# A change to a kernel

A Trainium2 kernel in Tile. Each change is traced through the code before it is run; then its result is given, and at the end why.

## The inputs

From the reference program:

~~~python
D_MODEL = 1024
BATCH = 1
SEQ = 512
DEPTH = 2
N_HEADS = 8
N_KV_HEADS = 2
HEAD_DIM = 64
ATTN_WIDTH = N_HEADS * HEAD_DIM
KV_WIDTH = N_KV_HEADS * HEAD_DIM
WINDOW = 128
BLOCK = 128
ROPE_DIM = HEAD_DIM // 4
ROPE_THETA = 500000.0
CONV_WIDTH = D_MODEL - ATTN_WIDTH
CONV_K = 3
MIX_WIDTH = ATTN_WIDTH + CONV_WIDTH
IN_WIDTH = ATTN_WIDTH + 2 * KV_WIDTH + 3 * CONV_WIDTH
SPLITS = (ATTN_WIDTH, ATTN_WIDTH + KV_WIDTH, ATTN_WIDTH + 2 * KV_WIDTH,
          ATTN_WIDTH + 2 * KV_WIDTH + CONV_WIDTH, ATTN_WIDTH + 2 * KV_WIDTH + 2 * CONV_WIDTH)
N_EXPERT_GROUPS = 4
EXPERTS_PER_GROUP = 8
N_EXPERTS = N_EXPERT_GROUPS * EXPERTS_PER_GROUP
TOP_K = 2
D_EXPERT = 512
MOE_BLOCK = 256
EPS = 1e-6
NEG_INF = -1e30
kernel_name = "hymba_style_hybrid_encoder"
_drawn_inputs = setup_inputs
def setup_inputs(seed: int = 0) -> dict:
    key = jax.random.key(seed)
    ks = jax.random.split(key, 17)
    f32 = jnp.float32
    nrm = lambda k, shape, scale: jax.random.normal(k, shape, f32) * scale
    res_scale = (2.0 * DEPTH) ** -0.5
    return {
        "x": nrm(ks[0], (BATCH, SEQ, D_MODEL), 1.0),
        "norm_mix": 1.0 + nrm(ks[1], (DEPTH, D_MODEL), 0.02),
        "w_in": nrm(ks[2], (DEPTH, D_MODEL, IN_WIDTH), D_MODEL ** -0.5),
        "attn_sink": nrm(ks[3], (DEPTH, N_HEADS), 0.5),
        "conv_w": nrm(ks[4], (DEPTH, CONV_K, CONV_WIDTH), CONV_K ** -0.5),
        "norm_attn_out": 1.0 + nrm(ks[5], (DEPTH, ATTN_WIDTH), 0.02),
        "norm_conv_out": 1.0 + nrm(ks[6], (DEPTH, CONV_WIDTH), 0.02),
        "w_out": nrm(ks[7], (DEPTH, MIX_WIDTH, D_MODEL), MIX_WIDTH ** -0.5 * res_scale),
        "norm_ffn": 1.0 + nrm(ks[8], (DEPTH, D_MODEL), 0.02),
        "w_router_group": nrm(ks[9], (DEPTH, D_MODEL, N_EXPERT_GROUPS), D_MODEL ** -0.5),
        "b_router_group": nrm(ks[10], (DEPTH, N_EXPERT_GROUPS), 0.01),
        "w_router_expert": nrm(ks[11], (DEPTH, D_MODEL, N_EXPERTS), D_MODEL ** -0.5),
        "b_router_expert": nrm(ks[12], (DEPTH, N_EXPERTS), 0.01),
        "w_expert_gate": nrm(ks[13], (DEPTH, N_EXPERTS, D_MODEL, D_EXPERT), D_MODEL ** -0.5),
        "w_expert_up": nrm(ks[14], (DEPTH, N_EXPERTS, D_MODEL, D_EXPERT), D_MODEL ** -0.5),
        "w_expert_down": nrm(ks[15], (DEPTH, N_EXPERTS, D_EXPERT, D_MODEL), D_EXPERT ** -0.5 * res_scale),
        "norm_final": 1.0 + nrm(ks[16], (D_MODEL,), 0.02),
    }
def setup_inputs(seed=0):
    import zlib
    import numpy as np
    out = dict(_drawn_inputs(seed))
    spreads = {}
    factors = {'attn_sink': 8.0,
     'norm_attn_out': 3.4,
     'norm_conv_out': 3.776,
     'norm_ffn': 2.805,
     'b_router_group': 5.68,
     'b_router_expert': 5.755,
     'norm_final': 2.864}
    for name, (base, spread) in spreads.items():
        noise = np.random.default_rng([zlib.crc32(name.encode()), seed]).standard_normal(out[name].shape)
        drawn = base * np.exp(spread * noise) if base else spread * noise
        out[name] = __import__('jax').numpy.asarray(drawn.astype(out[name].dtype))
    for name, factor in factors.items():
        out[name] = (out[name] * factor).astype(out[name].dtype)
    return out
~~~

## The kernel

This version passes the check below.

~~~python
from contextlib import ExitStack
import numpy as np
import concourse.bass as bass
import concourse.tile as tile
from concourse import mybir
from concourse._compat import with_exitstack
F32 = mybir.dt.float32
F32R = mybir.dt.float32r
BF16 = mybir.dt.bfloat16
I32 = mybir.dt.int32
AF = mybir.ActivationFunctionType
OP = mybir.AluOpType
AX = mybir.AxisListType
P = 128
D = 1024
S = 512
NT = S // P
ND = D // P
DEPTH = 2
H = 8
HD = 64
E = 32
G = 4
EG = 8
DE = 512
NEG = -1e30
EPS = 1e-6
ROPE = 16
HALF = 8
FAR = 65536.0
STATIC = 3
BLOCKS = [
    [(0, 64), (1, 64)],
    [(2, 64), (19, 32), (20, 32)],
    [(7, 64), (8, 64)],
    [(21, 32), (22, 32), (23, 32), (24, 32)],
    [(9, 64), (10, 64)],
    [(3, 128)],
    [(4, 96), (25, 32)],
    [(11, 64), (12, 64)],
    [(5, 96), (26, 32)],
    [(13, 64), (14, 64)],
    [(6, 96), (27, 32)],
    [(15, 64), (16, 64)],
    [(28, 32), (29, 32), (30, 32), (31, 32)],
    [(17, 64), (18, 64)],
]
NBLK = len(BLOCKS)
GROUPS = [[0]] + [[b, b + 1] for b in range(1, NBLK - 1, 2)] + [[NBLK - 1]]
GROUP_OF = [g for g, bs in enumerate(GROUPS) for _ in bs]
RANK, BASE, SLOTS, OFF, FIRST = [], [], [], [], []
for _b, _blk in enumerate(BLOCKS):
    FIRST.append(len(RANK))
    _o = 0
    for _r, _c in _blk:
        RANK.append(_r)
        BASE.append(_b * P + _o)
        SLOTS.append(_c)
        OFF.append(_o)
        _o += _c
    assert _o == P
assert sorted(RANK) == list(range(E)) and min(SLOTS) == 32 and RANK[:STATIC] == list(range(STATIC))
MAXB = 32
def tiles_of(off, n):
    out = []
    while n:
        w = 128 if n >= 128 else 64 if n >= 64 else 32
        out.append((off, w))
        off, n = off + w, n - w
    return out
_cols = {}
_n = 0
for _name, _w in (("id", P), ("tri", P), ("iota", S), ("tok", NT), ("base", 1), ("slots", 1), ("order", 1), ("below", E + 1),
                  ("force", E), ("first", E), ("rev", G), ("rank", 4)):
    _cols[_name] = (_n, _n + _w)
    _n += _w
C_N = _n
M_N = 2 * S + 3 * P + P
def shape_constants():
    c = np.zeros((P, C_N), np.float32)
    def put(name, v):
        a, b = _cols[name]
        c[:len(v), a:b] = v
    ones = np.ones((P, 1), np.float32)
    put("id", np.eye(P))
    put("tri", np.arange(P)[:, None] < np.arange(P)[None, :])
    put("iota", ones * np.arange(S)[None, :])
    put("tok", np.arange(P)[:, None] + P * np.arange(NT)[None, :] + 1)
    for name, v in (("base", BASE), ("slots", SLOTS), ("order", np.arange(E))):
        put(name, np.array(v)[:, None])
    put("below", np.arange(E)[:, None] < np.arange(E + 1)[None, :])
    force = (E - 1 - np.arange(E)).astype(np.float32)
    force[:STATIC] = 2.0 ** (21 - np.arange(STATIC))
    put("force", ones * force[None, :])
    put("first", np.eye(E)[:1].T * np.ones((1, E)))
    put("rev", ones * (G - np.arange(G))[None, :])
    a, _ = _cols["rank"]
    c[:E, a] = RANK
    c[:E, a + 1] = force
    c[:E, a + 2] = SLOTS
    m = np.zeros((P, M_N), np.float32)
    pos = np.arange(S, dtype=np.float32)
    inv = np.float32(500000.0) ** (-np.arange(0, ROPE, 2, dtype=np.float32) / np.float32(ROPE))
    ang = pos[:, None] * inv[None, :].astype(np.float32)
    cos, sin = np.cos(ang).astype(np.float32), np.sin(ang).astype(np.float32)
    m[:, :S] = 1.0
    for b in (0, HD):
        for d in range(HALF):
            m[b + d, 2 * S + 3 * P + b + d + HALF] = 1.0
            m[b + d + HALF, 2 * S + 3 * P + b + d] = -1.0
            for r in (b + d, b + d + HALF):
                m[r, :S] = cos[:, d]
                m[r, S:2 * S] = sin[:, d]
    qi, kj = np.arange(P)[:, None], np.arange(3 * P)[None, :]
    m[:, 2 * S:2 * S + 3 * P] = np.where(np.abs(kj - P - qi) <= P, 0.0, NEG)
    return np.concatenate([c, m], axis=1)
HEAD = "c0 c1 n0 c2 n1 t0 c3 n2 t1 n3 t2 w0 t3 w1"
R_ATT, R_CNV, R_W, R_F, R_L = 0, 4, 8, 20, 28
N4 = 34
N2 = 6
KEEP_MIX, KEEP_OUT, KEEP_ROUTE, KEEP_FIRST, KEEP_MOE = 19, 17, 4, 4, 8
class Engine:
    def __init__(self, tc, engine):
        self.tc, self.engine, self.pinned = tc, engine, False
    def __getattr__(self, name):
        fn = getattr(self.engine, name)
        return (lambda *args, **kw: self.tc.keep_in_program_order(fn(*args, **kw))) if self.pinned else fn
@with_exitstack
def trunk(ctx, tc, x_d, norm_mix, w_in, attn_sink, conv_w, norm_attn_out, norm_conv_out, w_out,
          norm_ffn, w_rg, b_rg, w_re, b_re, w_gate, w_up, w_down, norm_final, consts, out, overflow=True):
    nc = tc.nc
    V, A, T, GP = (Engine(tc, e) for e in (nc.vector, nc.scalar, nc.tensor, nc.gpsimd))
    ctx.enter_context(tc.manual_schedule(engines={mybir.EngineType.SP}))
    fix = ctx.enter_context(tc.tile_pool(name="fix", bufs=1))
    t4p = ctx.enter_context(tc.tile_pool(name="t4", bufs=N4))
    t2p = ctx.enter_context(tc.tile_pool(name="t2", bufs=N2))
    smp = ctx.enter_context(tc.tile_pool(name="sm", bufs=1))
    psp = ctx.enter_context(tc.tile_pool(name="ps", bufs=2, space=bass.MemoryType.PSUM))
    def t4(shape, dt=F32):
        return t4p.tile(list(shape), dt, name="t4", tag="t4")
    def t2(shape, dt=F32):
        return t2p.tile(list(shape), dt, name="t2", tag="t2")
    def ps(tag, shape=(P, 512)):
        return psp.tile(list(shape), F32, name=tag, tag=tag, bufs=1 if tag in "DF" else 2)
    def small(name, shape, dt=F32, bufs=1):
        return smp.tile(list(shape), dt, name=name, tag=name, bufs=bufs)
    def f(ap):
        return ap.bitcast(F32)
    todo = []
    live = {}
    mem = {"held": 0, "keep": KEEP_MIX, "routed": -1}
    expert_of = {}
    def rows(w, n):
        return w.rearrange("(k p) c -> p k c", p=P)
    def load(key, shape, src, gate=-1):
        todo.append((key, shape, src, gate))
    FT = [("k", 4), ("v", 5), (("q", 0), 0)]
    for c in range(4):
        FT += [(("u", c), 14 + c), (("c", c), 10 + c), (("b", c), 6 + c)]
        if c < 3:
            FT.append((("q", c + 1), c + 1))
    for l in range(DEPTH):
        load(("gm", l), (P, D), norm_mix[l][None, :].broadcast_to([P, D]))
        for n, (_, c) in enumerate(FT):
            load(("in", l, n), (P, ND, P), rows(w_in[l][:, c * P:(c + 1) * P], ND))
            if n == 0:
                load(("rope", l), (P, 2, S), consts[:, C_N:C_N + 2 * S].rearrange("p (a b) -> p a b", a=2))
                load(("mask", l), (P, 4 * P), consts[:, C_N + 2 * S:C_N + M_N])
        for kh in (1, 0):
            for n in range(2):
                for kk in range(2):
                    k0 = kh * 512 + kk * 256
                    load(("out", l, kh, n, kk), (P, 2, 512), rows(w_out[l][k0:k0 + 256, n * 512:(n + 1) * 512], 2))
        load(("gf", l), (P, D), norm_ffn[l][None, :].broadcast_to([P, D]))
        for blk in range(NBLK):
            os = range(FIRST[blk], FIRST[blk] + len(BLOCKS[blk]))
            part = [(kq, nm, w, o) for kq in range(4) for nm, w in (("g", w_gate), ("u", w_up)) for o in os]
            if blk:
                part.sort(key=lambda p: p[3] >= STATIC)
            for kq, nm, w, o in part:
                load((nm, l, o, kq), (P, 2, DE), (w, l, o, kq * 256, kq * 256 + 256), l if o >= STATIC else -1)
            for kq in range(4):
                for o in os:
                    load(("d", l, o, kq), (P, D), (w_down, l, o, kq * P, kq * P + P), l if o >= STATIC else -1)
    load(("gz",), (P, D), norm_final[None, :].broadcast_to([P, D]))
    todo.reverse()
    def expert(l, o):
        if (l, o) not in expert_of:
            expert_of[l, o] = nc.values_load(
                perm[l][o:o + 1, 0:1], engines=[mybir.EngineType.SP], min_val=0, max_val=E - 1,
                skip_runtime_bounds_check_because="a permutation of the experts' numbers")
        return expert_of[l, o]
    perm = {}
    def pump(most=10 ** 6):
        while most and todo and mem["held"] < N4 - mem["keep"] and todo[-1][3] <= mem["routed"]:
            key, shape, src, _ = todo.pop()
            if isinstance(src, tuple):
                w, l, o, k0, k1 = src
                if o < STATIC:
                    src = w[l, o][k0:k1]
                else:
                    src = w[l][bass.ds(expert(l, o), 1), k0:k1, :].rearrange("o p f -> (o p) f")
                if len(shape) == 3:
                    src = rows(src, shape[1])
            t = t4(shape)
            nc.sync.dma_start(t, src)
            live[key] = t
            mem["held"] += 1
            most -= 1
    def keep(n):
        mem["keep"] = n
        pump()
    def done(key):
        del live[key]
        mem["held"] -= 1
        pump()
    x = fix.tile([P, NT, D], F32, name="x")
    cst = fix.tile([P, C_N], F32, name="cst")
    npar = DEPTH * R_L
    par = t2([npar, P])
    sink = fix.tile([P, DEPTH, H], F32, name="sink")
    rb = fix.tile([P, DEPTH, G + E], F32, name="rb")
    wr = fix.tile([P, DEPTH, ND, G + E], F32, name="wr")
    def load_x(t):
        nc.sync.dma_start(x[:, t], x_d[0, t * P:(t + 1) * P, :])
    load_x(0)
    pump(1)
    nc.sync.dma_start(cst[:, :P], consts[:, :P])
    for t in range(1, NT):
        load_x(t)
    pump(6)
    nc.sync.dma_start(cst[:, P:], consts[:, P:C_N])
    for l in range(DEPTH):
        b = l * R_L
        for src, o, n in ((norm_attn_out, R_ATT, 4), (norm_conv_out, R_CNV, 4), (norm_ffn, R_F, ND)):
            nc.sync.dma_start(par[b + o:b + o + n, :], src[l].rearrange("(r p) -> r p", p=P))
        nc.sync.dma_start(par[b + R_W:b + R_W + 12, :], conv_w[l].rearrange("t (r p) -> (t r) p", p=P))
    nc.sync.dma_start(sink, attn_sink[None].broadcast_to([P, DEPTH, H]))
    pump(6)
    nc.sync.dma_start(rb[:, :, :G], b_rg[None].broadcast_to([P, DEPTH, G]))
    nc.sync.dma_start(rb[:, :, G:], b_re[None].broadcast_to([P, DEPTH, E]))
    for l in range(DEPTH):
        nc.sync.dma_start(wr[:, l, :, :G], w_rg[l].rearrange("(k p) e -> p k e", p=P))
        nc.sync.dma_start(wr[:, l, :, G:], w_re[l].rearrange("(k p) e -> p k e", p=P))
    pump()
    def C(name):
        a, b = _cols[name]
        return cst[:, a:b]
    ident, iota = C("id"), C("iota")
    onesf = fix.tile([P, 2], F32, name="onesf")
    V.memset(onesf, 1.0)
    onesb = fix.tile([P, P], BF16, name="onesb")
    V.memset(onesb, 1.0)
    manyb = fix.tile([P, E], BF16, name="manyb")
    V.memset(manyb, float(E))
    mhalf = fix.tile([P, 8], F32, name="mhalf")
    V.memset(mhalf, -0.5)
    trib = fix.tile([P, P], BF16, name="trib")
    prm = fix.tile([P, npar], F32, name="prm")
    def pin(*engines):
        for e in (V, A, T, GP):
            e.pinned = e in engines
    def late_parameters():
        pin(V, T)
        V.tensor_copy(trib, C("tri"))
        pp = ps("F", (P, P))
        T.transpose(pp[:, :npar], par, ident[:npar, :npar])
        V.tensor_copy(prm, pp[:, :npar])
        pin()
    def router_weights():
        for l in range(DEPTH):
            pin(V)
            V.tensor_tensor(wr[:, l], wr[:, l], prm[:, l * R_L + R_F:l * R_L + R_F + ND, None].to_broadcast([P, ND, G + E]),
                            op=OP.mult)
            pin()
    def transpose4(dst, srcs):
        for n, s in enumerate(srcs):
            T.transpose(dst[:, n * P:(n + 1) * P], s, ident)
    def rstd_of(ss, n, width):
        o = small("rstd", [P, 4], bufs=8)
        GP.tensor_scalar(o[:, :n], ss, 1.0 / width, EPS, op0=OP.mult, op1=OP.add)
        GP.tensor_tensor(o[:, :n], o[:, :n], mhalf[:, :n], op=OP.pow)
        return o
    def row_rstd(t):
        ss = small("ss", [P, 1], bufs=4)
        junk = t2([P, D], BF16)
        A.activation(junk, x[:, t], AF.Square, accum_out=ss)
        return rstd_of(ss, 1, D)
    def split(src, scale, hi, lo):
        if scale is None:
            A.activation(hi, src, AF.Copy)
            V.tensor_sub(lo, src, f(hi))
        else:
            A.activation(hi, src, AF.Copy, scale=scale)
            V.scalar_tensor_tensor(lo, src, scale, f(hi), op0=OP.mult, op1=OP.subtract)
    def halves(shape):
        return [[fix.tile(shape, F32R, name=f"{m}{n}", tag=f"{m}{n}") for n in range(2)] for m in ("hi", "lo")]
    wsp = {}
    def wsplit(l, n):
        hi, lo = t4([P, ND, P], F32R), t4([P, ND, P], F32R)
        split(live["in", l, n], None, hi, lo)
        wsp[n] = (hi, lo)
        done(("in", l, n))
    def mixer(l, before):
        b0 = l * R_L
        g_att, g_cnv = prm[:, b0 + R_ATT:b0 + R_ATT + 4], prm[:, b0 + R_CNV:b0 + R_CNV + 4]
        cw = prm[:, b0 + R_W:b0 + R_W + 12].rearrange("p (t c) -> p t c", t=3)
        hhi, hlo = halves([P, 4, S])
        pin(V, A, T)
        rs, hs = {}, {}
        def stage(what, t):
            if what == "c":
                before(t)
                rs[t] = row_rstd(t)
            elif what == "n":
                hs[t] = t4([P, D])
                V.scalar_tensor_tensor(hs[t], x[:, t], rs[t][:, 0:1], live["gm", l], op0=OP.mult, op1=OP.mult)
            elif what == "w":
                wsplit(l, t)
            else:
                h = hs.pop(t)
                for kh in range(2):
                    p = ps("B")
                    transpose4(p, [h[:, (kh * 4 + k) * P:(kh * 4 + k + 1) * P] for k in range(4)])
                    s = (slice(None), slice(None), slice(t * P, (t + 1) * P))
                    split(p.rearrange("p (k t) -> p k t", k=4), None, hhi[kh][s], hlo[kh][s])
        for what in HEAD.split():
            stage(what[0], int(what[1]))
        done(("gm", l))
        pin()
        rope, mask = live["rope", l], live["mask", l]
        cos, sin, rot = rope[:, 0], rope[:, 1], mask[:, 3 * P:4 * P]
        st, q, vt = {}, {}, t2([P, NT, P])
        kzt = [t4([P, 2, S]) for _ in range(2)]
        kz = {(g, hf): kzt[g][:, hf] for g in range(2) for hf in range(2)}
        qt = {}
        yc = [t4([P, 2, S]) for _ in range(2)]
        ya = [t4([P, 2, S]) for _ in range(2)]
        SM, PT, Y = {}, {}, {}
        def proj(n, p, k0, k1):
            hi, lo = wsp[n]
            for k in range(k0, k1):
                a, b = hhi[k // 4][:, k % 4], hlo[k // 4][:, k % 4]
                T.matmul(p, hi[:, k], a, start=k == 0, stop=False)
                T.matmul(p, hi[:, k], b, start=False, stop=False)
                T.matmul(p, lo[:, k], a, start=False, stop=k == ND - 1)
        def roped(p, scale):
            a, b = t2([P, S]), t2([P, S])
            A.activation(a, p, AF.Copy, scale=scale)
            w = ps("A")
            T.matmul(w, rot, a, start=True, stop=True)
            GP.tensor_mul(a, a, cos)
            V.tensor_mul(b, w, sin)
            return a, b
        def take(what, p):
            if what == "k":
                a, b = roped(p, 1.0)
                V.tensor_add(a, a, b)
                for g in range(2):
                    for hf in range(2):
                        z = kz[g, hf]
                        GP.memset(z[(1 - hf) * HD:(2 - hf) * HD], 0.0)
                        GP.tensor_copy(z[hf * HD:(hf + 1) * HD], a[g * HD:(g + 1) * HD])
            elif what == "v":
                a = t2([P, S])
                A.activation(a, p, AF.Copy)
                w = ps("A", (P, S))
                transpose4(w, [a[:, t * P:(t + 1) * P] for t in range(NT)])
                A.activation(vt, w.rearrange("p (t c) -> p t c", t=NT), AF.Copy)
            elif what[0] == "q":
                a, b = roped(p, HD ** -0.5)
                j = what[1]
                if j % 2 == 0:
                    qt[j // 2] = t4([P, 2, S])
                q[j] = qt[j // 2][:, j % 2]
                V.tensor_add(q[j], a, b)
            elif what[0] == "u":
                st["u"] = t2([P, S])
                A.activation(st["u"], p, AF.Copy)
            elif what[0] == "c":
                cu = t4([P, S + 2])
                GP.memset(cu[:, 0:1], 0.0)
                GP.memset(cu[:, S + 1:S + 2], 0.0)
                c, v = what[1], st["u"]
                V.tensor_mul(cu[:, 1:S + 1], p, v)
                A.activation(v, cu[:, 1:S + 1], AF.Copy, scale=cw[:, 1, c:c + 1])
                V.scalar_tensor_tensor(v, cu[:, 0:S], cw[:, 0, c:c + 1], v, op0=OP.mult, op1=OP.add)
                V.scalar_tensor_tensor(v, cu[:, 2:S + 2], cw[:, 2, c:c + 1], v, op0=OP.mult, op1=OP.add)
            else:
                c = what[1]
                V.tensor_mul(yc[c // 2][:, c % 2], p, st["u"])
                sums("c", c, yc[c // 2][:, c % 2])
        ssp = ps("F", (P, 2, NT))
        def sums(half, c, y):
            sq = t2([P, S])
            A.activation(sq, y, AF.Square)
            n = 0 if half == "c" else 1
            for t in range(NT):
                T.matmul(ssp[:, n, t:t + 1], sq[:, t * P:(t + 1) * P], onesf[:, 0:1], start=n == 0 and c == 0 and t == 0,
                         stop=c == 3, skip_group_check=True)
        def half_rstd(n):
            s = small("hs", [P, NT], bufs=2)
            V.tensor_copy(s, ssp[:, n])
            return rstd_of(s, NT, 512)
        def span(i):
            return max(i - 1, 0), min(i + 1, NT - 1)
        def scores(u):
            j, i = u
            k0, k1 = span(i)
            w, m0 = (k1 - k0 + 1) * P, (k0 - i + 1) * P
            nb = small("nb", [P, 4, 2], bufs=3)
            sm = t4([P, 2, 3 * P])
            for hf in range(2):
                h = 2 * j + hf
                s = ps("C")
                T.matmul(s[:, :w], q[j][:, i * P:(i + 1) * P], kz[j // 2, hf][:, k0 * P:(k1 + 1) * P],
                         start=True, stop=True)
                V.tensor_tensor_reduce(sm[:, hf, :w], s[:, :w], mask[:, m0:m0 + w], 1.0,
                                       sink[:, l, h:h + 1], OP.add, OP.max, nb[:, 0, hf:hf + 1])
            V.tensor_scalar(nb[:, 1], nb[:, 0], -1.0, None, op0=OP.mult)
            V.tensor_add(nb[:, 3], sink[:, l, 2 * j:2 * j + 2], nb[:, 1])
            for hf in range(2):
                A.activation(sm[:, hf, :w], sm[:, hf, :w], AF.Exp, bias=nb[:, 1, hf:hf + 1],
                             accum_out=nb[:, 2, hf:hf + 1])
            A.activation(nb[:, 3], nb[:, 3], AF.Exp)
            SM[u] = (sm, nb)
        def normalise(u):
            k0, k1 = span(u[1])
            w = (k1 - k0 + 1) * P
            sm, nb = SM[u]
            V.tensor_add(nb[:, 2], nb[:, 2], nb[:, 3])
            V.reciprocal(nb[:, 2], nb[:, 2])
            for hf in range(2):
                V.tensor_scalar(sm[:, hf, :w], sm[:, hf, :w], nb[:, 2, hf:hf + 1], None, op0=OP.mult)
        def turn(u):
            k0, k1 = span(u[1])
            n = k1 - k0 + 1
            sm, _ = SM.pop(u)
            pt = t4([P, 2, 3 * P])
            for hf in range(2):
                w = ps("B")
                transpose4(w, [sm[:, hf, b * P:(b + 1) * P] for b in range(n)])
                A.activation(pt[:, hf, :n * P], w[:, :n * P], AF.Copy)
            PT[u] = pt
        def values(u):
            j, i = u
            k0, k1 = span(i)
            pt = PT.pop(u)
            if i == 0:
                Y[j] = ps("D")
            g = j // 2
            for b in range(k1 - k0 + 1):
                for hf in range(2):
                    T.matmul(Y[j][hf * HD:(hf + 1) * HD, i * P:(i + 1) * P], vt[:, k0 + b, g * HD:(g + 1) * HD],
                             pt[:, hf, b * P:(b + 1) * P], start=b == 0, stop=b == k1 - k0)
            if i == NT - 1:
                V.tensor_copy(ya[j // 2][:, j % 2], Y[j])
                sums("a", j, ya[j // 2][:, j % 2])
                del Y[j], q[j]
        units = {}
        for j in range(4):
            for i in range(NT):
                units[4 + 4 * j + i] = (j, i)
        def step(n, body):
            a, b = units.get(n), units.get(n - 1)
            if a:
                scores(a)
            body[0]()
            if a:
                normalise(a)
            if b:
                turn(b)
            body[1]()
            if b:
                values(b)
        nf = len(FT)
        for n in range(nf):
            p = ps("A")
            def first():
                proj(n, p, 0, 4)
                if n + 2 < nf:
                    if n < 2:
                        pin(V, A)
                    wsplit(l, n + 2)
                    pin()
                if l == 0 and n == 2:
                    late_parameters()
                if l == 0 and n == 10:
                    router_weights()
            def second():
                proj(n, p, 4, ND)
                take(FT[n][0], p)
                del wsp[n]
            step(n, (first, second))
        done(("rope", l))
        keep(KEEP_OUT)
        yhi, ylo = halves([P, 4, S])
        for c in range(4):
            split(yc[c // 2][:, c % 2], g_cnv[:, c:c + 1], yhi[1][:, c], ylo[1][:, c])
        rc = half_rstd(0)
        wo = {}
        def osplit(kh, n, kk):
            hi, lo = t4([P, 2, S], F32R), t4([P, 2, S], F32R)
            split(live["out", l, kh, n, kk], None, hi, lo)
            wo[kh, n, kk] = (hi, lo)
            done(("out", l, kh, n, kk))
        def out_group(kh, n, t, rr):
            p = ps("A")
            s = slice(t * P, (t + 1) * P)
            for k in range(4):
                hi, lo = wo[kh, n, k // 2]
                T.matmul(p, yhi[kh][:, k, s], hi[:, k % 2], start=k == 0, stop=False)
                T.matmul(p, yhi[kh][:, k, s], lo[:, k % 2], start=False, stop=False)
                T.matmul(p, ylo[kh][:, k, s], hi[:, k % 2], start=False, stop=k == 3)
            xs = x[:, t, n * 512:(n + 1) * 512]
            V.scalar_tensor_tensor(xs, p, rr[:, t:t + 1], xs, op0=OP.mult, op1=OP.add)
        groups = [(1, n, t) for n in range(2) for t in range(NT)]
        for kk in range(2):
            osplit(1, 0, kk)
        n = nf
        while groups:
            a, b = groups.pop(0), groups.pop(0)
            if a[1:] == (0, 2):
                for kk in range(2):
                    osplit(1, 1, kk)
            step(n, (lambda: out_group(*a, rc), lambda: out_group(*b, rc)))
            n += 1
        done(("mask", l))
        for c in range(4):
            split(ya[c // 2][:, c % 2], g_att[:, c:c + 1], yhi[0][:, c], ylo[0][:, c])
        ra = half_rstd(1)
        for n in range(2):
            for kk in range(2):
                osplit(0, n, kk)
        tok = router(l)
        for t in range(NT):
            out_group(0, 0, t, ra)
            if t == NT - 1:
                tok.logits(t, 0)
            if t:
                tok(t - 1)
            out_group(0, 1, t, ra)
        keep(KEEP_ROUTE)
        tok(NT - 1)
        return tok.st
    def router(l):
        gf = live["gf", l]
        hx = {}
        L = small("L", [P, NT, G + E])
        v = small("rv", [P, 24, NT])
        w32 = t4([P, 6, NT, E])
        me, oh1, oh2, wk, ge, rks = (w32[:, n] for n in range(6))
        ab = small("ab", [P, NT, E], BF16)
        m8 = small("m8", [P, NT, 8])
        i8 = small("i8", [P, NT, 8], mybir.dt.uint32)
        rev, io32 = C("rev"), iota[:, :E]
        lg = {}
        def logits(t, kh):
            if kh == 0:
                lg[t] = ps("C", (P, G + E))
            p = ps("B")
            transpose4(p, [x[:, t, (kh * 4 + k) * P:(kh * 4 + k + 1) * P] for k in range(4)])
            xt = t2([P, 4, P])
            A.activation(xt, p.rearrange("p (k t) -> p k t", k=4), AF.Copy)
            for k in range(4):
                T.matmul(lg[t], xt[:, k], wr[:, l, kh * 4 + k], start=kh == 0 and k == 0, stop=kh == 1 and k == 3)
        def tok(t):
            rs = row_rstd(t)
            for kh in range(2):
                if t < NT - 1 or kh:
                    logits(t, kh)
            V.scalar_tensor_tensor(L[:, t], lg.pop(t), rs[:, 0:1], rb[:, l], op0=OP.mult, op1=OP.add)
            w = small("w4", [P, 3, G], bufs=2)
            V.tensor_reduce(v[:, 0, t:t + 1], L[:, t, :G], axis=AX.X, op=OP.max)
            V.scalar_tensor_tensor(w[:, 0], L[:, t, :G], v[:, 0, t:t + 1], rev, op0=OP.is_ge, op1=OP.mult)
            V.tensor_reduce(v[:, 3, t:t + 1], w[:, 0], axis=AX.X, op=OP.max)
            V.tensor_scalar(w[:, 1], rev, v[:, 3, t:t + 1], 1.0, op0=OP.is_equal, op1=OP.subtract)
            V.scalar_tensor_tensor(me[:, t].rearrange("p (g e) -> p g e", g=G), w[:, 1, :, None].to_broadcast([P, G, EG]),
                                   -NEG, L[:, t, G:].rearrange("p (g e) -> p g e", g=G), op0=OP.mult, op1=OP.add)
            V.max(m8[:, t], me[:, t])
            V.max_index(i8[:, t], m8[:, t], me[:, t])
            V.tensor_scalar(oh1[:, t], io32, i8[:, t, 0:1], None, op0=OP.is_equal)
            V.scalar_tensor_tensor(ab[:, t], io32, i8[:, t, 1:2], oh1[:, t], op0=OP.is_equal, op1=OP.add)
            V.tensor_scalar(oh2[:, t], io32, i8[:, t, 1:2], None, op0=OP.is_equal)
            h = t4([P, D])
            if t % 2 == 0:
                n = 1 - t // 2
                hx[t // 2] = [fix.tile([P, 2, D], F32R, name=f"{m}{n}", tag=f"{m}{n}") for m in ("hi", "lo")]
            hi, lo = (m[:, t % 2] for m in hx[t // 2])
            if t < NT - 1:
                V.scalar_tensor_tensor(h, x[:, t], rs[:, 0:1], gf, op0=OP.mult, op1=OP.mult)
                A.activation(hi, h, AF.Copy)
                (GP if t < 2 else V).tensor_sub(lo, h, f(hi))
                return
            cut = [slice(n * 512, (n + 1) * 512) for n in range(2)]
            for s in cut:
                A.activation(h[:, s], x[:, t, s], AF.Copy, scale=rs[:, 0:1])
                GP.tensor_mul(h[:, s], h[:, s], gf[:, s])
            for s in cut:
                A.activation(hi[:, s], h[:, s], AF.Copy)
                GP.tensor_sub(lo[:, s], h[:, s], f(hi[:, s]))
            done(("gf", l))
        tok.logits = logits
        tok.st = dict(hx=hx, L=L, v=v, oh1=oh1, oh2=oh2, wk=wk, me=me, ge=ge, rks=rks, ab=ab, m8=m8)
        return tok
    def route(l, q, first):
        ab, v, rks, ge, sv = q["ab"], q["v"], q["rks"], q["ge"], q["me"]
        a0 = _cols["rank"][0]
        kc, kr = ps("A", (P, 4)), ps("A", (P, E))
        T.matmul(kc[:E, 0:1], ident[:E, :E], cst[:E, a0 + 1:a0 + 2], start=True, stop=False)
        T.matmul(kr[:E], C("first")[:E], C("force")[:E], start=True, stop=False)
        for t in range(NT):
            T.matmul(kc[:E, 0:1], ab[:, t], manyb[:, 0:1], start=False, stop=t == NT - 1)
        for t in range(NT):
            T.matmul(kr[:E], manyb, ab[:, t], start=False, stop=t == NT - 1)
        rk = ps("D", (P, NT, E))
        n0 = len(BLOCKS[0])
        far = small("far", [P, NT, n0])
        oh = t4([P, NT, P], F32R)
        for t in range(NT):
            for u in range(t):
                T.matmul(rk[:, t], onesb, ab[:, u], start=u == 0, stop=False)
            T.matmul(rk[:, t], trib, ab[:, t], start=t == 0, stop=True)
            V.scalar_tensor_tensor(far[:, t], ab[:, t, :n0], -FAR, rk[:, t, :n0], op0=OP.mult, op1=OP.add)
            for e in range(n0):
                V.tensor_scalar(oh[:, t, OFF[e]:OFF[e] + SLOTS[e]], iota[:, :SLOTS[e]], far[:, t, e:e + 1], FAR,
                                op0=OP.subtract, op1=OP.is_equal)
        q["oh"] = oh
        rest = first()
        sc = small("sc", [E, 8])
        V.tensor_copy(sc[:, 0:1], kc[:E, 0:1])
        above = small("above", [E, E], BF16)
        V.tensor_scalar(above, kr[:E], sc[:, 0:1], None, op0=OP.is_lt)
        rp = ps("B", (P, E))
        T.matmul(rp, onesb[:E], above, start=True, stop=True)
        mt = small("mt", [E, E])
        V.tensor_scalar(mt, rp[:E], cst[:E, a0:a0 + 1], None, op0=OP.is_equal)
        pf = small("pf", [E, E])
        V.tensor_tensor(pf, mt, iota[:E, :E], op=OP.mult)
        V.tensor_reduce(sc[:, 1:2], pf, axis=AX.X, op=OP.add)
        pm = small("perm", [E, 1], I32, bufs=2)
        V.tensor_copy(pm, sc[:, 1:2])
        perm[l] = pm
        rest()
        V.tensor_copy(rks, rk)
        bp = ps("A", (P, 3, E))
        for n, name in enumerate(("slots", "base", "order")):
            T.matmul(bp[:, n], C(name)[:E].to_broadcast([E, P]), mt, start=True, stop=True)
        bc = [bp[:, n, None, :].to_broadcast([P, NT, E]) for n in range(3)]
        V.tensor_tensor(ge, rks, bc[0], op=OP.is_ge)
        V.scalar_tensor_tensor(sv, ge, FAR, rks, op0=OP.mult, op1=OP.add)
        V.tensor_tensor(sv, sv, bc[1], op=OP.add)
        for t in range(NT):
            for n, oh in ((0, q["oh1"]), (1, q["oh2"])):
                V.tensor_tensor_reduce(q["wk"][:, t], sv[:, t], oh[:, t], 1.0, 0.0, OP.mult, OP.add, v[:, 16 + n, t:t + 1])
        rows_b = small("rowsb", [P, 2, E])
        V.tensor_copy(rows_b[:, 0], bp[:, 0])
        V.tensor_copy(rows_b[:, 1], bp[:, 2])
        q.update(sc=sc, mt=mt, rows=rows_b)
    def gates(q):
        v, wk, m8 = q["v"], q["wk"], q["m8"]
        def col(n):
            return v[:, n, :]
        w = small("g4", [P, NT, G])
        V.tensor_tensor(w, q["L"][:, :, :G], v[:, 0, :, None].to_broadcast([P, NT, G]), op=OP.subtract)
        A.activation(w, w, AF.Exp)
        V.tensor_tensor(col(8), m8[:, :, 1], m8[:, :, 0], op=OP.subtract)
        A.activation(col(8), col(8), AF.Exp)
        V.tensor_reduce(col(1), w, axis=AX.X, op=OP.add)
        V.reciprocal(col(2), col(1))
        V.tensor_scalar(col(9), col(8), 1.0, None, op0=OP.add)
        V.reciprocal(col(9), col(9))
        V.tensor_tensor(col(10), col(2), col(9), op=OP.mult)
        V.tensor_tensor(col(11), col(10), col(8), op=OP.mult)
        gt = small("gt", [P, NT, E])
        io32 = iota[:, None, :E].to_broadcast([P, NT, E])
        ob = q["rows"][:, 1, None, :].to_broadcast([P, NT, E])
        for n, oh in ((0, q["oh1"]), (1, q["oh2"])):
            V.tensor_tensor(wk, oh, ob, op=OP.mult)
            V.tensor_reduce(col(18 + n), wk, axis=AX.X, op=OP.add)
            V.tensor_tensor(wk, io32, v[:, 18 + n, :, None].to_broadcast([P, NT, E]), op=OP.is_equal)
            V.tensor_tensor(gt if n == 0 else wk, wk, v[:, 10 + n, :, None].to_broadcast([P, NT, E]), op=OP.mult)
        V.tensor_add(gt, gt, wk)
        sq = small("sq", [P, len(GROUPS) - 1, 2, NT])
        for g in range(1, len(GROUPS)):
            GP.tensor_scalar(sq[:, g - 1], v[:, 16:18, :], -float(GROUPS[g][0] * P), None, op0=OP.add)
        return gt, sq
    def past(q):
        v, oh1, oh2, wk, ab = (q[n] for n in ("v", "oh1", "oh2", "wk", "ab"))
        def col(n):
            return v[:, n, :]
        sc = q["sc"]
        cn = ps("B", (P, 4))
        a0 = _cols["rank"][0]
        for t in range(NT):
            T.matmul(cn[:E, 0:1], ab[:, t], onesb[:, 0:1], start=t == 0, stop=t == NT - 1)
        T.matmul(cn[:E, 1:2], q["mt"], cst[:E, a0 + 2:a0 + 3], start=True, stop=True)
        V.tensor_copy(sc[:, 3:4], cn[:E, 1:2])
        V.tensor_tensor(sc[:, 2:3], cn[:E, 0:1], sc[:, 3:4], op=OP.subtract)
        V.tensor_scalar(sc[:, 5:6], sc[:, 2:3], 0.0, None, op0=OP.is_gt)
        for b in range(1, 4):
            V.tensor_scalar(sc[:, 6:7], sc[:, 2:3], float(P * b), None, op0=OP.is_gt)
            V.tensor_tensor(sc[:, 5:6], sc[:, 5:6], sc[:, 6:7], op=OP.add)
        nbb = t2([E, P])
        V.tensor_copy(nbb, sc[:, 5:6].to_broadcast([E, P]))
        bp = ps("B", (P, E + 1))
        T.matmul(bp, nbb, C("below")[:E], start=True, stop=True)
        bs = small("bs", [P, E + 1])
        V.tensor_copy(bs, bp)
        rb_ = small("rowso", [P, E])
        V.scalar_tensor_tensor(rb_, bs[:, :E], float(P), q["rows"][:, 0], op0=OP.mult, op1=OP.subtract)
        V.tensor_scalar(rb_, rb_, 1.0, None, op0=OP.add)
        ov = q["me"]
        V.tensor_tensor(ov, q["rks"], rb_[:, None, :].to_broadcast([P, NT, E]), op=OP.add)
        V.tensor_tensor(ov, ov, q["ge"], op=OP.mult)
        for n, oh in ((0, oh1), (1, oh2)):
            V.tensor_tensor(wk, oh, ov, op=OP.mult)
            V.tensor_reduce(col(20 + n), wk, axis=AX.X, op=OP.add)
            V.tensor_scalar(col(20 + n), col(20 + n), -1.0, None, op0=OP.add)
        eb = t4([1, MAXB, E])
        V.tensor_tensor(eb, bs[0:1, None, 1:E + 1].to_broadcast([1, MAXB, E]),
                        iota[0:1, :MAXB, None].to_broadcast([1, MAXB, E]), op=OP.is_le)
        et = small("et", [1, MAXB])
        V.tensor_reduce(et, eb, axis=AX.X, op=OP.add)
        V.tensor_scalar(et, et, float(E - 1), None, op0=OP.min)
        ni = small("ni", [1, 4], I32)
        V.tensor_copy(ni[:, 0:1], bs[0:1, E:E + 1])
        return et, ni
    def spill(l, q, et, ni):
        hx, v = q["hx"], q["v"]
        def col(n):
            return v[:, n, :]
        jc = small("jc", [P, 1])
        V.memset(jc, 0.0)
        nblk = nc.values_load(ni[0:1, 0:1], min_val=0, max_val=MAXB,
                              skip_runtime_bounds_check_because="an expert's slots are 32 at least: fewer blocks than experts")
        wbuf = [t4([P, D]) for _ in range(4)]
        with tc.If(nblk > 0), tc.For_i(0, nblk, 1):
            e1 = small("e1", [1, MAXB])
            V.tensor_scalar(e1, iota[0:1, :MAXB], jc[0:1, 0:1], None, op0=OP.is_equal)
            V.tensor_tensor(e1, e1, et, op=OP.mult)
            ef = small("ef", [1, 1])
            V.tensor_reduce(ef, e1, axis=AX.X, op=OP.add)
            ei = small("ei", [1, 1], I32)
            V.tensor_copy(ei, ef)
            ev = nc.values_load(ei[0:1, 0:1], engines=[mybir.EngineType.SP], min_val=0, max_val=E - 1,
                                skip_runtime_bounds_check_because="an expert's number, at most 31")
            sl = small("sl", [P, 2, NT])
            js = small("js", [P, 1])
            V.tensor_scalar(js, jc, float(P), None, op0=OP.mult)
            for n in range(2):
                V.tensor_scalar(sl[:, n], col(20 + n), js, None, op0=OP.subtract)
            oh = t2([P, NT, P], F32R)
            og = t2([P, NT, P])
            wk1 = t2([P, NT, P])
            for t in range(NT):
                V.tensor_scalar(oh[:, t], iota[:, :P], sl[:, 0, t:t + 1], None, op0=OP.is_equal)
                V.tensor_scalar(wk1[:, t], iota[:, :P], sl[:, 1, t:t + 1], None, op0=OP.is_equal)
                V.tensor_scalar(og[:, t], f(oh[:, t]), v[:, 10, t:t + 1], None, op0=OP.mult)
                V.scalar_tensor_tensor(og[:, t], wk1[:, t], v[:, 11, t:t + 1], og[:, t], op0=OP.mult, op1=OP.add)
                V.tensor_tensor(oh[:, t], f(oh[:, t]), wk1[:, t], op=OP.add)
            hg = t4([P, ND, P])
            for c in range(ND):
                p = ps("B")
                for t in range(NT):
                    for n, hp in enumerate(hx[t // 2]):
                        T.matmul(p[:, :P], hp[:, t % 2, c * P:(c + 1) * P], oh[:, t],
                                 start=t == 0 and n == 0, stop=t == NT - 1 and n == 1)
                V.tensor_copy(hg[:, c], p[:, :P])
            pg, pu = ps("A"), ps("A")
            for k in range(ND):
                w = wbuf[k % 4].rearrange("p (a b) -> p a b", a=2)
                for n, src in ((0, w_gate), (1, w_up)):
                    nc.sync.dma_start(w[:, n], src[l][bass.ds(ev, 1), k * P:(k + 1) * P, :].rearrange("o p f -> (o p) f"))
                T.matmul(pg, hg[:, k], w[:, 0], start=k == 0, stop=k == ND - 1)
                T.matmul(pu, hg[:, k], w[:, 1], start=k == 0, stop=k == ND - 1)
            a = wk1.rearrange("p t s -> p (t s)")
            A.activation(a, pg, AF.Silu)
            V.tensor_mul(a, a, pu)
            p = ps("B")
            transpose4(p, [a[:, c * P:(c + 1) * P] for c in range(4)])
            at = t2([P, 4, P])
            V.tensor_copy(at, p.rearrange("p (c t) -> p c t", c=4))
            py = [ps("C"), ps("C")]
            for c in range(4):
                w = wbuf[c]
                nc.sync.dma_start(w, w_down[l][bass.ds(ev, 1), c * P:(c + 1) * P, :].rearrange("o p f -> (o p) f"))
                for n in range(2):
                    T.matmul(py[n], at[:, c], w[:, n * 512:(n + 1) * 512], start=c == 0, stop=c == 3)
            y = t4([P, D])
            for n in range(2):
                V.tensor_copy(y[:, n * 512:(n + 1) * 512], py[n])
            for t in range(NT):
                p = ps("B")
                T.transpose(p[:, :P], og[:, t], ident)
                ot = wk1[:, t]
                V.tensor_copy(ot, p[:, :P])
                for n in range(2):
                    pc = ps("C")
                    T.matmul(pc, ot, y[:, n * 512:(n + 1) * 512], start=True, stop=True)
                    xs = x[:, t, n * 512:(n + 1) * 512]
                    V.tensor_add(xs, xs, pc)
            V.tensor_scalar(jc, jc, 1.0, None, op0=OP.add)
    def moe(l, before):
        hg, tg, yy, ohq = {}, {}, {}, {}
        st = {}
        def onehot(g, s):
            oh = t4([P, NT, len(GROUPS[g]) * P], F32R)
            for t in range(NT):
                io = iota[:, :oh.shape[2]]
                V.tensor_scalar(oh[:, t], io, s(0, t), None, op0=OP.is_equal)
                V.scalar_tensor_tensor(oh[:, t], io, s(1, t), f(oh[:, t]), op0=OP.is_equal, op1=OP.add)
            ohq[g] = oh
        def gather_one(g):
            b, = GROUPS[g]
            oh, hs = ohq[g], t4([P, D])
            hg[b] = t4([P, ND, P])
            pn = [ps("F"), ps("C")]
            for t in range(NT):
                for n in range(2):
                    for m, hp in enumerate(st["hx"][t // 2]):
                        T.matmul(pn[n], oh[:, t], hp[:, t % 2, n * 512:(n + 1) * 512],
                                 start=t == 0 and m == 0, stop=t == NT - 1 and m == 1)
            def rest():
                for n in range(4):
                    s = slice(n * 256, (n + 1) * 256)
                    A.activation(hs[:, s], pn[n // 2][:, n % 2 * 256:(n % 2 + 1) * 256], AF.Copy)
                    p = ps("B", (P, 2, P))
                    for c in range(2):
                        T.transpose(p[:, c], hs[:, (2 * n + c) * P:(2 * n + c + 1) * P], ident)
                    A.activation(hg[b][:, 2 * n:2 * n + 2], p, AF.Copy)
            return rest
        def gather(g, c0, c1):
            bs = GROUPS[g]
            if c0 == 0:
                for b in bs:
                    hg[b] = t4([P, ND, P])
            oh = ohq[g]
            for c in range(c0, c1, 2):
                p = ps("B", (P, 2, 256))
                for cc in range(2):
                    for t in range(NT):
                        for m, hp in enumerate(st["hx"][t // 2]):
                            T.matmul(p[:, cc], hp[:, t % 2, (c + cc) * P:(c + cc + 1) * P], oh[:, t],
                                     start=t == 0 and m == 0, stop=t == NT - 1 and m == 1)
                for j, b in enumerate(bs):
                    A.activation(hg[b][:, c:c + 2, :], p[:, :, j * P:(j + 1) * P], AF.Copy)
        def slots(g):
            oh = ohq.pop(g)
            for j, b in enumerate(GROUPS[g]):
                m, o0 = len(BLOCKS[b]), FIRST[b]
                p = ps("B", (P, 8))
                for t in range(NT):
                    T.matmul(p[:, 0:1], f(oh[:, t, j * P:(j + 1) * P]), C("tok")[:, t:t + 1], start=t == 0, stop=t == NT - 1)
                for t in range(NT):
                    T.matmul(p[:, 1:1 + m], f(oh[:, t, j * P:(j + 1) * P]), st["gt"][:, t, o0:o0 + m],
                             start=t == 0, stop=t == NT - 1)
                a = small("tg", [P, 2], bufs=4)
                V.tensor_scalar(a[:, 0:1], p[:, 0:1], -1.0, None, op0=OP.add)
                for i in range(m):
                    for s, w in tiles_of(OFF[o0 + i], SLOTS[o0 + i]):
                        V.tensor_copy(a[s:s + w, 1:2], p[s:s + w, 1 + i:2 + i])
                tg[b] = a
        def block(b, between):
            os = range(FIRST[b], FIRST[b] + len(BLOCKS[b]))
            pieces = [(o, s, w) for o in os for s, w in tiles_of(OFF[o], SLOTS[o])]
            pg, pu = ps("A"), ps("A")
            for kq in range(4):
                for nm, p in (("g", pg), ("u", pu)):
                    for k in range(2):
                        for o, s, w in pieces:
                            T.matmul(p[s:s + w], hg[b][:, kq * 2 + k, s:s + w], live[nm, l, o, kq][:, k],
                                     start=kq == 0 and k == 0, stop=kq == 3 and k == 1)
                    for o in os:
                        done((nm, l, o, kq))
                between.get(kq, lambda: None)()
            del hg[b]
            a = t2([P, DE])
            A.activation(a, pg, AF.Silu)
            V.tensor_mul(a, a, pu)
            between.get("a", lambda: None)()
            p = ps("B")
            transpose4(p, [a[:, c * P:(c + 1) * P] for c in range(4)])
            at = t2([P, 4, P])
            A.activation(at, p.rearrange("p (c t) -> p c t", c=4), AF.Copy)
            between.get("y", lambda: None)()
            py = [ps("C"), ps("C")]
            for c in range(4):
                for n in range(2):
                    for o, s, w in pieces:
                        T.matmul(py[n][s:s + w], at[:, c, s:s + w], live["d", l, o, c][:, n * 512:(n + 1) * 512],
                                 start=c == 0, stop=c == 3)
                for o in os:
                    done(("d", l, o, c))
            yhi, ylo = t4([P, D], F32R), t4([P, D], F32R)
            for n in range(2):
                s = slice(n * 512, (n + 1) * 512)
                split(py[n], tg[b][:, 1:2], yhi[:, s], ylo[:, s])
            gm = t2([P, S], F32R)
            V.tensor_scalar(gm, iota, tg[b][:, 0:1], None, op0=OP.is_equal)
            yy[b] = (yhi, ylo, gm)
        def combine(b, ts=range(NT), tags="DF"):
            yhi, ylo, gm = yy[b]
            for t in ts:
                for n in range(2):
                    s = slice(n * 512, (n + 1) * 512)
                    p = ps(tags[n])
                    T.matmul(p, gm[:, t * P:(t + 1) * P], yhi[:, s], start=True, stop=False)
                    T.matmul(p, gm[:, t * P:(t + 1) * P], ylo[:, s], start=False, stop=True)
                    V.tensor_add(x[:, t, s], x[:, t, s], p)
        q = mixer(l, before)
        st["hx"] = q["hx"]
        def first():
            ohq[0] = q["oh"]
            return gather_one(0)
        route(l, q, first)
        mem["routed"] = l
        keep(KEEP_FIRST)
        st["gt"], sq = gates(q)
        for b in range(NBLK):
            if b == 1:
                over = past(q)
                mem["keep"] = KEEP_MOE
            if b == NBLK - 1:
                mem["keep"] = KEEP_MIX
            g = GROUP_OF[b]
            btw = {}
            if b:
                btw[0] = lambda: combine(b - 1)
            if b == 0:
                btw["a"] = lambda: slots(0)
            if g + 1 < len(GROUPS):
                if b == GROUPS[g][0]:
                    btw[1] = lambda: onehot(g + 1, lambda m, t: sq[:, g, m, t:t + 1])
                if b == GROUPS[g][-1]:
                    if len(GROUPS[g + 1]) == 1:
                        btw[2] = lambda: gather_one(g + 1)()
                    else:
                        btw[2 if b else 3] = lambda: gather(g + 1, 0, 4)
                        btw[3 if b else "a"] = (lambda: gather(g + 1, 4, ND)) if b else lambda: (slots(0), gather(g + 1, 4, ND))
                    btw["y"] = lambda: slots(g + 1)
            block(b, btw)
        if overflow:
            spill(l, q, *over)
        return lambda t: combine(NBLK - 1, [t], ("DF", "AA")[t % 2])
    def nothing(t):
        pass
    before = nothing
    for l in range(DEPTH):
        before = moe(l, before)
    gz = live[("gz",)]
    for t in range(NT):
        before(t)
        rs = row_rstd(t)
        o = t4([P, D])
        V.scalar_tensor_tensor(o, x[:, t], rs[:, 0:1], gz, op0=OP.mult, op1=OP.mult)
        nc.sync.dma_start(out[0, t * P:(t + 1) * P, :], o)
_INS = ["x", "norm_mix", "w_in", "attn_sink", "conv_w", "norm_attn_out", "norm_conv_out", "w_out", "norm_ffn",
        "w_router_group", "b_router_group", "w_router_expert", "b_router_expert", "w_expert_gate", "w_expert_up",
        "w_expert_down", "norm_final"]
_OUTS = [((1, S, D), "float32")]
def build(shapes, **kw):
    import concourse.bacc as _bacc
    nc = _bacc.Bacc("TRN2", target_bir_lowering=False, num_devices=1)
    args = []
    for name in _INS + ["consts"]:
        args.append(nc.dram_tensor(f"in_{name}_dram", shapes[f"in_{name}_dram"], F32, kind="ExternalInput").ap())
    for i, (shape, dtype) in enumerate(_OUTS):
        args.append(nc.dram_tensor(f"out_{i}_dram", shape, mybir.dt.from_np(np.dtype(dtype)), kind="ExternalOutput").ap())
    with tile.TileContext(nc, schedule_with_timeline_sim=True) as tc:
        trunk(tc, *args, **kw)
    return nc
def kernel(**inputs):
    from concourse.bass_utils import run_bass_kernel_spmd as _run
    arrays = {f"in_{name}_dram": np.ascontiguousarray(inputs[name]) for name in _INS}
    arrays["in_consts_dram"] = shape_constants()
    nc = build({k: a.shape for k, a in arrays.items()})
    res = _run(nc, [arrays], core_ids=[0])
    return res.results[0]["out_0_dram"]
~~~

## The check

Each version is built for the chip and then run in the instruction-level simulator with its race detector on. The run must end, and the outputs must be finite and agree with the reference within bounds. A version can fail by a data race, a semaphore race, a deadlock, NaN or inf, wrong values, a read of memory that it has not written, or a refusal by the build. The simulator fills memory that was never written with NaN and refuses most reads of bytes that still belong to an earlier tile. Tile gives a tile its slot at its first write; tiles of one tag take their slots in the order in which the code first writes them, while other ready work may be reordered; a deadlock over slots is found when the kernel is built. The race detector takes semaphore waits and drains, with what follows from them, as order. Queue order serves between TensorE's matmuls and transposes, except in the row-tile case below; on another engine it does not order a compute instruction's write after an earlier compute instruction's read, whatever the distance. It also counts as data races, when nothing orders them, two engines on one PSUM bank and 32-partition quadrant, reads included; two matmuls from different row tiles of one tiling mode into one bank and quadrant; and two Pool instructions in which different Q7 cores both read or both write the same 16 partitions, the cores being counted from each operand's start partition. A wait on an engine's compute instruction covers its earlier compute instructions. Most reads of SBUF or PSUM bytes last written under another tensor's name are refused, padding included.

## Change 1, to the kernel above

~~~diff
--- before.py
+++ after.py
@@ -247,14 +247,14 @@
         a, b = _cols[name]
         return cst[:, a:b]
     ident, iota = C("id"), C("iota")
-    onesf = fix.tile([P, 2], F32, name="onesf")
-    V.memset(onesf, 1.0)
+    onesf = fix.tile([P, 1], F32, name="onesf")
+    V.memset(onesf, 1.0 / 512)
+    mhalf = fix.tile([P, 4], F32, name="mhalf")
+    V.memset(mhalf, -0.5)
     onesb = fix.tile([P, P], BF16, name="onesb")
     V.memset(onesb, 1.0)
     manyb = fix.tile([P, E], BF16, name="manyb")
     V.memset(manyb, float(E))
-    mhalf = fix.tile([P, 8], F32, name="mhalf")
-    V.memset(mhalf, -0.5)
     trib = fix.tile([P, P], BF16, name="trib")
     prm = fix.tile([P, npar], F32, name="prm")
     def pin(*engines):
@@ -276,16 +276,16 @@
     def transpose4(dst, srcs):
         for n, s in enumerate(srcs):
             T.transpose(dst[:, n * P:(n + 1) * P], s, ident)
-    def rstd_of(ss, n, width):
+    def rstd_of(mean, n):
         o = small("rstd", [P, 4], bufs=8)
-        GP.tensor_scalar(o[:, :n], ss, 1.0 / width, EPS, op0=OP.mult, op1=OP.add)
+        V.tensor_scalar(o[:, :n], mean, EPS, None, op0=OP.add)
         GP.tensor_tensor(o[:, :n], o[:, :n], mhalf[:, :n], op=OP.pow)
         return o
     def row_rstd(t):
         ss = small("ss", [P, 1], bufs=4)
         junk = t2([P, D], BF16)
-        A.activation(junk, x[:, t], AF.Square, accum_out=ss)
-        return rstd_of(ss, 1, D)
+        A.activation(junk, x[:, t], AF.Square, scale=D ** -0.5, accum_out=ss)
+        return rstd_of(ss, 1)
     def split(src, scale, hi, lo):
         if scale is None:
             A.activation(hi, src, AF.Copy)
@@ -396,12 +396,10 @@
             A.activation(sq, y, AF.Square)
             n = 0 if half == "c" else 1
             for t in range(NT):
-                T.matmul(ssp[:, n, t:t + 1], sq[:, t * P:(t + 1) * P], onesf[:, 0:1], start=n == 0 and c == 0 and t == 0,
+                T.matmul(ssp[:, n, t:t + 1], sq[:, t * P:(t + 1) * P], onesf, start=n == 0 and c == 0 and t == 0,
                          stop=c == 3, skip_group_check=True)
         def half_rstd(n):
-            s = small("hs", [P, NT], bufs=2)
-            V.tensor_copy(s, ssp[:, n])
-            return rstd_of(s, NT, 512)
+            return rstd_of(ssp[:, n], NT)
         def span(i):
             return max(i - 1, 0), min(i + 1, NT - 1)
         def scores(u):
~~~

### Trace

**Step 1. The hunks.**
- Constants: `onesf` goes from [P, 2] of 1.0 to [P, 1] of 1.0/512. `mhalf` goes from [P, 8] to [P, 4] and its memset moves above those of `onesb` and `manyb`. Both are SBUF, pool `fix`.
- `rstd_of(mean, n)`: the `width` argument goes. The first instruction moves from GP (`mult`, `add`) to V (`add` EPS only). The GP `pow` stays. Tag `rstd`, bufs 8.
- `row_rstd`: `Square` gains `scale=D ** -0.5`; the call loses `D`. Tags `ss` (bufs 4) and `t2`.
- `sums`: the moving operand is `onesf` whole. PSUM tag `F`, tile `ssp` (P, 2, NT).
- `half_rstd`: tag `hs` and its V copy are gone; `ssp[:, n]` is passed straight to `rstd_of`.

**Step 2. Constants and their readers.** Does any remaining read exceed the smaller tiles? `onesf` is read only in `sums`, as [P, 1]; the output is `ssp[:, n, t:t + 1]`, one column, and the stationary operand is [128, 128], so shapes agree. `mhalf[:, :n]` is read with n = 1 from `row_rstd` and n = NT = 4 from `half_rstd`; 4 columns suffice. Both memsets cover the whole tile, stand before every reader and keep their names, so no unwritten byte is read. The move among independent memsets carries no dependency. Space can only shrink here, and `hs` disappears.

**Step 3. Arithmetic, row form.** D ** -0.5 = 1/32. An ACTIVATE computes func(scale·in + bias), so each element is (x/32)² = x²/1024, and the accumulator sums these to the mean of squares. The old value was the sum times 1/1024. Scaling by a power of two is exact away from underflow. V adds 1e-6, then GP raises to -0.5. This is the same quantity; `junk` is bf16 but nobody reads it, and `accum_out=ss` is F32 as before.

**Step 4. Arithmetic, half form.** Each `sums` matmul gives Σ sq · (1/512). 1/512 is exact, and four calls (c = 0..3) accumulate 512 channels. The result is the mean; EPS is added once. Both callers of `half_rstd` pass through this path, and no other caller of `rstd_of` is printed, so no stale `width` argument or doubly divided value remains.

**Step 5. Operands of the moved instruction.** In `V.tensor_scalar(o[:, :n], mean, EPS, None, op0=OP.add)`, mean is `ssp[:, n]` of [P, 4] in PSUM for the half form, and `ss` of [P, 1] in SBUF for the row form. Would GP be reading PSUM? The Trainium skill's PSUM page forbids GpSimd any PSUM operand, but the engine of this instruction is V, which may read PSUM, with one tensor input from it. The GP `pow` reads `o` and `mhalf`, both SBUF. The one-op form with `None` as second scalar is legal and also appears in `V.tensor_scalar(nb[:, 1], nb[:, 0], -1.0, None, op0=OP.mult)`.

**Step 6. The PSUM bank of `ssp`.** Who else touches it when V reads? The `c` sums come from `take` at FT indices 5, 9, 12 and 15 if counted crudely; the list is k, v, q0, then u, c, b, q in fours: u0 3, c0 4, b0 5, q1 6, b1 9, b2 13, b3 17. So the correct indices are 5, 9, 13 and 17. The last precedes `rc = half_rstd(0)` in the code. Some `a` sums write columns of half 1 before and after that read. The removed `V.tensor_copy(s, ssp[:, n])` was a V read of the same columns at the same place; the new V read takes its position, so Tile's bank-level dependency between T and V applies to it: T's earlier writes precede it, T's later `a` writes wait for it. Only V and T touch the bank; A reads `y` and writes `sq`, both in SBUF.

The start flag is still set only at n == 0, c == 0, t == 0, the first matmul at FT index 5. The first `a` sum needs `values((0, 3))`, unit 7, taken at step 8, so it comes later and does not lose its bits.

The next `F` tile is `gather_one`'s `ps("F")`. Its slot waits for the release of `ssp`, whose last reader is now the V `tensor_scalar` in `half_rstd(1)`. That precedes it in the code, so no slot cycle appears.

**Step 7. Order inside `rstd_of`.** V writes `o`, then GP reads and rewrites it. This is a new cross-engine pair on one tracked tile, so Tile puts a semaphore wait on GP. Consumers (V scalar pointers, A's `scale=rs[:, 0:1]`) depend on GP's write as before. GP's in-place `pow` starts at partition 0 for every operand, so each Q7 core stays on its own 16 partitions; the former GP-to-GP pair is gone.

**Step 8. Reuse of slots.** Tile 9 of tag `rstd` takes the slot of tile 1. In layer 0 the order is head 1–4, `rc` 5, `ra` 6, router 7–10. Tile 9 (router t = 2) is now first written by V, while tile 1 was read by V in stage `n0`. Does queue order alone stand between a V read and a later V write? Queue order would not be enough, but the slot's release depends on all accessors and Tile tracks WAR, emitting a wait where the tick has not been observed. Independently, `n0`'s output `h` feeds T transposes, later V work waits on T, and tile 9's V instruction waits on A's `Square`, which follows from out-projection results on V. Ordered.

`ss`, bufs 4: tile 5 (router t = 0) reuses tile 1's slot, written by A, last read by V instead of GP. A's write needs a wait on V, supplied by the same release.

**Step 9. Pinning.** In the head `pin(V, A, T)` holds, so the new V instruction falls into V's program order: c0, c1, n0, c2, n1, t0... Could this close a cycle? The V instruction of c2 waits for A's Square of t = 2; A has before it only Squares 0 and 1. The V instruction of c3 waits for A's Square 3, which follows A's splits of t0; those need T's transposes of h0, and h0 comes from V's n0, earlier in V's order. n2 waits for GP's `pow` of c2, and GP waits only for V's c2. Last trip: c3 precedes n3. In layer 1, `before(t)` emits T matmuls and V adds ahead of A's Square, also in program order. x tiles arrive from SP loads issued before any of this. Every edge runs forward in the code, so the added waits delay V but do not cycle. Tag `t2` keeps its six slots and its users' order; `junk` is still touched by A alone.

**Step 10. Other engine rules.** The new V instruction has one tensor input, and no V instruction here has two SBUF tensor inputs that start in different quadrants, so the two-input quadrant hang cannot arise. `mean` and `o` start at partition 0. The ACTIVATE scale is an immediate, legal on A.

**Step 11. Weighing.** No step left a fault. The riskiest new access is V's direct read of `ssp[:, n]` in PSUM; it is closed by taking the engine and place of the removed `V.tensor_copy(s, ssp[:, n])`. Next is V as first writer of `rstd` slots, closed by the tile release with its tracked accessors. The forecast is that the version builds, ends without races and gives the same values up to rounding.

Verdict before the run: it passes the check (chance of passing: 92 in 100).

### Result

The version passed the check.

## Why change 1 passed

A near version was refused by the build:

~~~text
AssertionError: tensor_scalar on nc.gpsimd: op0=add and op1=pow must each be one of bypass, add, subtract, mult, max, min, is_equal, is_gt, is_ge, is_le, is_lt, the Pool engine's TENSOR_SCALAR op set (neuron-cc: NCC_IXCG966 "Instruction engine check failed (Pool)"; a bit-vector op pair is a Vector-engine-only form there, NCC_IBIR766). not_equal and the bit-vector ops run on nc.vector.tensor_scalar; divide, pow, mod and abs_max on neither engine's tensor_scalar
  line 325, in mixer: stage(what[0], int(what[1]))
  line 311, in stage: rs[t] = row_rstd(t)
  line 285, in row_rstd: return rstd_of(ss, 1)
  line 279, in rstd_of: GP.tensor_scalar(o[:, :n], mean, EPS, -0.5, op0=OP.add, op1=OP.pow)
~~~

From that version to this one:

~~~diff
--- before.py
+++ after.py
@@ -250,4 +250,6 @@
     onesf = fix.tile([P, 1], F32, name="onesf")
     V.memset(onesf, 1.0 / 512)
+    mhalf = fix.tile([P, 4], F32, name="mhalf")
+    V.memset(mhalf, -0.5)
     onesb = fix.tile([P, P], BF16, name="onesb")
     V.memset(onesb, 1.0)
@@ -277,5 +279,6 @@
     def rstd_of(mean, n):
         o = small("rstd", [P, 4], bufs=8)
-        GP.tensor_scalar(o[:, :n], mean, EPS, -0.5, op0=OP.add, op1=OP.pow)
+        V.tensor_scalar(o[:, :n], mean, EPS, None, op0=OP.add)
+        GP.tensor_tensor(o[:, :n], o[:, :n], mhalf[:, :n], op=OP.pow)
         return o
     def row_rstd(t):
~~~

The likeliest place to break is `rstd_of`, which must add EPS and raise to -0.5 on engines that allow each operation and can reach `mean`. The passing lines split the work: `V.tensor_scalar(o[:, :n], mean, EPS, None, op0=OP.add)`, then `GP.tensor_tensor(o[:, :n], o[:, :n], mhalf[:, :n], op=OP.pow)`.

The near version fused both in `GP.tensor_scalar(o[:, :n], mean, EPS, -0.5, op0=OP.add, op1=OP.pow)`. The message refuses it because `pow` is outside the Pool engine's TENSOR_SCALAR op set; it adds that neither engine's tensor_scalar takes `pow`. That rule comes from the message. The two-tensor form with `mhalf` was accepted by the build, which is why the `mhalf` tile had to return, four columns wide for n up to 4.

The first split line closes a second risk. `half_rstd` passes `ssp[:, n]`, a PSUM operand, which the Trainium skill forbids to GpSimd. The near version stopped earlier, in `row_rstd`, so that refusal was not run. V may read PSUM, and its read replaces `V.tensor_copy(s, ssp[:, n])` at the same point, under Tile's ordering against the `sums` matmuls.

The values agree: (x/32)² summed over 1024 elements, and 512 squares each weighted by 1/512, are both means before EPS is added.

On a chip. No chip run of this version is shown, and a pass in the simulator leaves that open.

The trace in hindsight. The forecast was right. Step 5 decided it: the instruction that reads `mean` runs on V, and the GP `pow` reads only SBUF. Steps 3 and 4 settle the means.

The recount gives b at FT indices 5, 9, 13 and 17, the first `a` sums at step 8, and the ninth `rstd` tile at router t = 2, as the trace ends up with.

The pass settles for the checker the doubts of steps 6, 8 and 9 about the `ssp` read, `rstd` slot reuse and the pinned head. Steps 6 to 8 rest on Tile's dependency tracking rather than on a printed wait. The trace did not ask whether GP's `pow` is legal in its form; that line is unchanged.

To carry over. When a scale-and-add followed by a power is regrouped across engines, check each op against the instruction form on that engine (here `pow` only as a two-tensor op on Pool), and check whether any caller now passes a PSUM operand, which Pool cannot read.
